# A change to a kernel

A Trainium2 kernel in raw Bass. Each change is traced through the code before it is run; then its result is given, and at the end why.

## The inputs

From the reference program:

~~~python
D_MODEL = 1024
BATCH = 1
SEQ = 1024
DEPTH = 2
DEC_BATCH = 8
DEC_SEQ = 8
PAST_LEN = 256
PAGE_SIZE = 128
N_A_LAYERS = DEPTH // 2
N_B_LAYERS = DEPTH - N_A_LAYERS
D_FF = 4 * D_MODEL
EPS = 1e-6
A_HEADS = 8
A_DK = D_MODEL // A_HEADS
A_DV = D_MODEL // A_HEADS
A_QK_W = A_HEADS * A_DK
A_V_W = A_HEADS * A_DV
A_CONV = 4
A_CHUNK = 64
A_CONV_W = 2 * A_QK_W + A_V_W
A_IN_W = A_CONV_W + A_V_W + 2 * A_HEADS
B_HEADS = 8
B_HD = D_MODEL // (2 * B_HEADS)
B_QK_W = B_HEADS * 2 * B_HD
B_V_W = B_HEADS * 2 * B_HD
ROPE_THETA = 500000.0
ROT_DIM = B_HD // 4
Q_BLOCK = 128
kernel_name = "yoco_gdn_diffattn_step"
~~~

The reference program's inputs, by name, type and shape:

~~~text
x_prompt: float32 [1, 1024, 1024]
x_sample: float32 [8, 8, 1024]
cache_k: float32 [20, 128, 8, 2, 64]
cache_v: float32 [20, 128, 8, 128]
page_table: int32 [8, 2]
state_delta: float32 [1, 8, 8, 128, 128]
state_conv: float32 [1, 8, 3, 3072]
ln_mix: float32 [2, 1024]
ln_mlp: float32 [2, 1024]
w_up: float32 [2, 1024, 4096]
w_down: float32 [2, 4096, 1024]
w_in_a: float32 [1, 1024, 4112]
conv_a: float32 [1, 4, 3072]
a_log: float32 [1, 8]
dt_bias: float32 [1, 8]
o_norm_a: float32 [1, 128]
w_out_a: float32 [1, 1024, 1024]
ln_kv: float32 [1024]
w_kv: float32 [1024, 2048]
k_norm: float32 [64]
w_q_b: float32 [1, 1024, 1024]
q_norm_b: float32 [1, 64]
lam_q1: float32 [1, 64]
lam_k1: float32 [1, 64]
lam_q2: float32 [1, 64]
lam_k2: float32 [1, 64]
subln_b: float32 [1, 128]
w_out_b: float32 [1, 1024, 1024]
~~~

## The kernel

This version passes the check below. Parts that the changes do not touch are left out, as marked.

~~~python
import math
import numpy as np
import concourse.bass as bass
from concourse import mybir
F32 = mybir.dt.float32
F32R = mybir.dt.float32r
BF16 = mybir.dt.bfloat16
I32 = mybir.dt.int32
ALU = mybir.AluOpType
ACT = mybir.ActivationFunctionType
AX = mybir.AxisListType
ds = bass.ds
P = 128
# ... lines 14 to 16 left out
NB, NQ = 8, 8
NS = NB * NQ
T = SEQ + NS
GRP = 364
TP = 3 * GRP
# ... lines 22 to 32 left out
B_HD = 64
ROT = B_HD // 4
# ... lines 35 to 39 left out
NEG = -1e30
def causal_mask():
    j, i = np.arange(P)[:, None], np.arange(P)[None, :]
    prompt = (i >= j).astype(np.float32)
    sample = ((i >= j) & (i // NQ == j // NQ)).astype(np.float32)
    return np.stack([prompt, prompt, prompt, sample], 1)
def level_masks():
    j, i = np.arange(P)[:, None], np.arange(P)[None, :]
    out = []
    for l in range(LV):
        b = 1 << l
        out.append(-((i // (2 * b) == j // (2 * b)) & (i % (2 * b) >= b) & (j % (2 * b) < b)).astype(np.float32))
    return np.stack(out, 1)
def rope_tables():
    pos = np.concatenate([np.arange(SEQ), np.tile(PAST + np.arange(NQ), NB), np.zeros(TP - T)]).astype(np.float32)
    inv = (np.float32(THETA) ** (-np.arange(0, ROT, 2, dtype=np.float32) / np.float32(ROT))).astype(np.float32)
    ang = inv[:, None] * pos[None, :]
    cos, sin = np.ones((P, TP), np.float32), np.zeros((P, TP), np.float32)
    for m in range(2):
        for half in range(2):
            r = slice(m * B_HD + half * ROT // 2, m * B_HD + (half + 1) * ROT // 2)
            cos[r], sin[r] = np.cos(ang), np.sin(ang)
    return np.stack([cos, sin], 1)
def rope_swap():
    r = np.zeros((P, P), np.float32)
    for m in range(2):
        for a in range(ROT // 2):
            one, two = m * B_HD + a, m * B_HD + ROT // 2 + a
# ... lines 68 to 71 left out
    def __init__(self, nc, name, per=1):
        self.sem, self.per = nc.alloc_semaphore(name), per
    def at(self, i, k=None):
        v = i * self.per + (self.per if k is None else k)
        return max(v, 0) if isinstance(v, int) else v
class Slab:
    def __init__(self, n0, per=0, j=0):
# ... lines 79 to 81 left out
        self.half = n0 // 2 + (per // 2) * j
def Next(s):
    n0, per, j = s.args
    return Slab(n0 + 1, per, j)
def program(nc, x_prompt, x_sample, cache_k, cache_v, page_table, state_delta, state_conv,
# ... lines 87 to 92 left out
    class Region:
        def __init__(self, at):
            self.at = at
        def tensor(self, name, shape, dt=F32):
            size = int(np.prod(shape[1:])) * (2 if dt == BF16 else 4)
            t = nc.alloc_sbuf_tensor_at(name, shape, dt, offset=base + self.at)
            self.at += (size + 31) // 32 * 32
            assert self.at <= top, (name, self.at, top)
            return t
    mem = Region(0)
# ... lines 103 to 119 left out
    PS = nc.alloc_psum_tensor("ps", [P, 8, 512], F32)
# ... lines 121 to 131 left out
    def scale_slab(pool, s, g):
        pool.wait_ge(w_dma[s.slot], 16 * s.half + 16)
# ... lines 134 to 146 left out
    def slab_products(s, bank, xh, xl, ks, chunks, cols=None, first=True, last=True):
        for k in ks:
            for t, (w, x) in enumerate(((WH, xh), (WH, xl), (WL, xh))):
# ... lines 150 to 161 left out
    mem = Region(work_at)
# ... lines 163 to 166 left out
    LROW = mem.tensor("lam_row", [1, 2, 2, B_HD])
    LPROD = mem.tensor("lam_prod", [1, 2, B_HD])
# ... lines 169 to 172 left out
    keep = Region(top - 12288)
# ... lines 174 to 204 left out
    def start_sync(sp):
        def const(dst, a, name):
            sp.dma_start(dst, nc.inline_tensor(np.ascontiguousarray(a), name).ap()).then_inc(c_in, 16)
        const(IDENT[:, :], np.eye(P, dtype=np.float32), "c_ident")
        xs = x_sample.rearrange("b q d -> (b q) d")
        for t in range(U):
            if t == 4:
                const(ONES[:, :], np.ones((P, P), np.float32), "c_ones")
                rows = [(0, ln_mix[0]), (8, ln_mix[1]), (16, ln_mlp[0]), (24, ln_mlp[1]), (32, ln_kv)]
                for r, v in rows:
# ... lines 215 to 217 left out
                for m in range(2):
                    c = slice(m * B_HD, (m + 1) * B_HD)
# ... lines 220 to 223 left out
                for n, v in enumerate((lam_q1, lam_k1, lam_q2, lam_k2)):
# ... lines 225 to 227 left out
                const(BM[:, :], np.repeat(np.eye(NB, dtype=np.float32), NQ, 0), "c_batch")
# ... lines 229 to 267 left out
    def start_scalar(act):
        exp_ln_set()
        for t in range(U):
# ... lines 271 to 279 left out
            for half in range(2):
                ins = nc.scalar.activation(XH[:, 4 * half:4 * half + 4, t * P:t * P + w],
                                           PS[:, b + half, :].rearrange("p (k c) -> p k c", k=4)[:, :, 0:w], ACT.Copy)
# ... lines 283 to 294 left out
    def start_vector(dve):
# ... lines 296 to 301 left out
        for t in range(U):
# ... lines 303 to 309 left out
            for half in range(2):
                c = (slice(None), slice(4 * half, 4 * half + 4), slice(t * P, t * P + w))
                ins = nc.vector.tensor_tensor(XL[c], PS[:, b + half, :].rearrange("p (k c) -> p k c", k=4)[:, :, 0:w],
# ... lines 313 to 323 left out
    mem = Region(work_at)
    RP = [mem.tensor(f"conv_in_prompt{i}", [P, TAPS - 1 + SEQ]) for i in range(2)]
    RS = [mem.tensor(f"conv_in_sample{i}", [P, NB, TAPS - 1 + NQ]) for i in range(2)]
# ... lines 327 to 350 left out
    SB8 = Region(a_lt).tensor("state_sample", [P, NB, P])
    SQ = Region(a_at).tensor("squares", [P, TP])
    EC = Region(a_t).tensor("exp_cg", [P, UW])
    WT = Region(a_t).tensor("w_t", [P, U, P])
    DT = Region(a_u).tensor("decay_t", [P, UW])
    KBT = Region(a_y).tensor("k_beta_t", [P, UW])
    UZ = Region(a_y).tensor("u_by_batch", [NS, NB, P])
    RN = Region(a_k).tensor("head_rstd", [P, TP])
    mem = Region(a_lt)
# ... lines 360 to 375 left out
    def gates_sync(sp):
# ... lines 377 to 382 left out
        bo = np.kron(np.eye(P // NQ), np.ones((NQ, NQ))).astype(np.float32)
        sp.dma_start(BO8[:, :], nc.inline_tensor(bo, "c_batch_ones").ap()).then_inc(gp, 16)
        bm = np.zeros((P, NB), np.float32)
        bm[:NS] = np.repeat(np.eye(NB, dtype=np.float32), NQ, 0)
# ... lines 387 to 392 left out
    def gates_tensor(pe):
# ... lines 394 to 396 left out
        for k in range(KC):
            for t, (w, x) in enumerate(((WBH, XH), (WBH, XL), (WBL, XH))):
# ... lines 399 to 534 left out
    def cols(u, n=1):
        return slice(u * P, (u + n) * P)
# ... lines 537 to 540 left out
    def b3(bank, n=3):
# ... lines 542 to 610 left out
    def delta_levels_tensor(pe, h):
        def half(r):
# ... lines 613 to 639 left out
        for r in range(NR):
            half(r)
# ... lines 642 to 672 left out
    def scan_sample_u(pe, h):
# ... lines 674 to 677 left out
        for b in range(NB):
            nc.tensor.matmul(PS[:, 3, b * NQ:(b + 1) * NQ], SB8[:, b, :], WT[:, last, b * NQ:(b + 1) * NQ],
                             start=(b == 0), stop=False, skip_group_check=True)
        mm = nc.tensor.matmul(PS[:, 3, 0:NS], VB[:, last, :], UI[:, last, 0:NS], start=False, stop=True,
                              skip_group_check=True)
        mm.then_inc(d_pu.sem, 1)
    def scan_sample_o(pe, h):
# ... lines 685 to 688 left out
        for b in range(NB):
            nc.tensor.matmul(PS[:, 3, b * NQ:(b + 1) * NQ], SB8[:, b, :],
                             QD[:, last * P + b * NQ:last * P + (b + 1) * NQ],
                             start=(b == 0), stop=False, skip_group_check=True)
        pe.wait_ge(d_uc.sem, d_uc.at(h))
        mm = nc.tensor.matmul(PS[:, 3, 0:NS], U8[:, :], ATT[0:NS, last, 0:NS], start=False, stop=True,
                              skip_group_check=True)
        mm.then_inc(d_po.sem, 1)
    def scan_sample_state(pe, h):
# ... lines 698 to 700 left out
        for half in range(2):
            mm = nc.tensor.matmul(PS[:, 5 - half, :], KD[0:NS, last, :], UZ[:, 4 * half:4 * half + 4, :],
# ... lines 703 to 850 left out
    def delta_main_vector(dve, h):
# ... lines 852 to 861 left out
        for G in range(NG):
            c = slice(G * GW, (G + 1) * GW)
# ... lines 864 to 896 left out
    def state_vector(dve, h, t):
# ... lines 898 to 908 left out
        for half in range(2):
            b = slice(4 * half, 4 * half + 4)
            nc.vector.tensor_tensor(SB8[:, b, :], SB8[:, b, :], PS[:, 5 - half, :].rearrange("p (b c) -> p b c", b=4),
                                    ALU.add).then_inc(d_st.sem, 1)
    def conv_tap(dve, h, g, s, w):
# ... lines 914 to 921 left out
        for out, src in ((QKV[s][:, 0:SEQ], RP[s % 2][:, w:w + SEQ]),
                         (QKV[s][:, SEQ:T].rearrange("p (b q) -> p b q", b=NB), RS[s % 2][:, :, w:w + NQ])):
# ... lines 924 to 928 left out
    def evacuate(dve, g, s):
# ... lines 930 to 946 left out
        nc.vector.tensor_tensor(q[:, :, o:o + NQ], PS[:, 2, r:r + NS].rearrange("p (b q) -> p b q", b=NB),
# ... lines 948 to 952 left out
        nc.vector.tensor_copy(TAIL[:, s, o:o + NB * o].rearrange("p (b w) -> p b w", b=NB),
                              q[:, :, NQ:NQ + o]).then_inc(a_ev.sem, 1)
# ... lines 955 to 1094 left out
    mem = Region(mix_at)
    OL = mem.tensor("mix_lo", [P, H, TP], F32R)
    mem = Region(mix_at)
    HID0 = [mem.tensor(f"hidden0_{n}", [P, 4, TP], F32R) for n in ("hi", "lo")]
    mem = Region(work_at)
# ... lines 1100 to 1104 left out
    YT = Region(work_at).tensor("y_rows", [P, 2, D])
    mem = Region(work_at)
    HID1 = [mem.tensor(f"hidden1_{n}", [P, 4, TP], F32R) for n in ("hi", "lo")]
    HID = [HID0, HID1]
    def flat(ap):
        return ap.rearrange("p a c -> p (a c)")
    def chunk(t, m):
        return t[:, m, :] if isinstance(m, int) else flat(t[:, ds(m, 1), :])
# ... lines 1113 to 1136 left out
        def tensor(self, pe):
            def body(j):
                for s in range(2):
                    n = self.slab(j, s)
                    pe.wait_ge(w_lo.sem, w_lo.at(n.n))
                    pe.wait_ge(self.free.sem, self.free.at(2 * j + s - 2))
                    for k in range(KC):
                        if isinstance(j, int) and s == 0:
                            pe.wait_ge(self.lo.sem, self.lo.at(k))
                        mm = slab_products(n, 3 * s, OH, OL, [k], KC)
                    mm.then_inc(w_used.sem, 1)
            body(0)
            with pe.Fori(1, KC // 2) as j:
                body(j)
# ... lines 1151 to 1202 left out
    class Mlp:
        def __init__(self, name, nb, layer, gain_col, before, next_gain, last):
            self.nb, self.layer, self.gain, self.next_gain, self.last = nb, layer, gain_col, next_gain, last
            self.before = before
            self.half = Steps(nc, name + "_down_half")
# ... lines 1208 to 1219 left out
        def steps(self, part, j):
            if part == "head":
                order, n, o, u, d, per = [("up", 0, 0)], 0, 0, 0, 0, (0, 0, 0, 0)
            elif part == "loop":
# ... lines 1224 to 1236 left out
            after = [x[0] for x in out[1:]] + ["next" if part == "tail" else "up"]
            return [(*x, a) for x, a in zip(out, after)]
        def run(self, eng, body):
            def part(name, j):
                for x in self.steps(name, j):
                    body(name, *x)
            part("head", 0)
            with eng.Fori(0, 3) as j:
                part("loop", j)
            part("tail", 0)
# ... lines 1247 to 1255 left out
        def sync(self, sp):
            def body(part, kind, g, par, s, n, o, op, u, up, d, after):
                if part != "head" or s >= 2:
                    self.load(sp, kind, g, s, n)
            self.run(sp, body)
        def tensor(self, pe):
            def body(part, kind, g, par, s, n, o, op, u, up, d, after):
                first = part == "head" and s == 0
                pe.wait_ge(w_lo.sem, w_lo.at(n.n))
                if kind == "up":
                    pe.wait_ge(self.free.sem, self.free.at(o - 2))
                    for k in range(KC):
                        if first:
                            self.before.x_ready(pe, k)
                        mm = slab_products(n, 3 * op, XH, XL, [k], KC)
                    mm.then_inc(w_used.sem, 1)
                    if first:
                        pe.wait_ge(self.before.sums.sem, self.before.sums.at(KC - 1))
                        for c in range(3):
                            if c == 2:
                                pe.wait_ge(self.rs.sem, self.rs.at(0, 1))
                            nc.tensor.matmul(PS[:, 6 + c % 2, 0:GRP], ONES[:, :], SQA[:, c * GRP:(c + 1) * GRP],
                                             start=True, stop=True).then_inc(self.ss.sem, 1)
                    return
                if s == 0:
                    pe.wait_ge(self.lo.sem, self.lo.at(4 * g + 3))
                for a in range(2):
                    pe.wait_ge(self.free.sem, self.free.at(o + a - 2))
                    mm = slab_products(n, 3 * ((op + a) % 2), HID[par][0], HID[par][1], range(4), 4,
                                       cols=slice(a * P, (a + 1) * P))
                    mm.then_inc(self.half.sem if a == 0 else w_used.sem, 1)
            self.run(pe, body)
        def scalar(self, act):
            def body(part, kind, g, par, s, n, o, op, u, up, d, after):
                if after != "next" or not self.last:
                    hi_slab(act, Next(n))
                if part == "head" and s == 0:
# ... lines 1293 to 1305 left out
                elif part == "tail" and g == 7 and not self.last:
# ... lines 1307 to 1313 left out
        def vector(self, dve):
            def body(part, kind, g, par, s, n, o, op, u, up, d, after):
                if after != "next" or not self.last:
                    lo_slab(dve, Next(n))
                if kind == "up":
                    dve.wait_ge(w_used.sem, w_used.at(n.n))
                    if part == "head" and s == 0:
# ... lines 1321 to 1325 left out
                for a in range(2):
                    m = 2 * s + a
                    if a == 0:
                        dve.wait_ge(self.half.sem, self.half.at(d))
                    else:
                        dve.wait_ge(w_used.sem, w_used.at(n.n))
                    if s == 0 and a == 0:
                        dve.wait_ge(self.free.sem, self.free.at(o, 0))
                    nc.vector.tensor_tensor(grouped(ACC[:, m, :]), banks(3 * ((op + a) % 2)), grouped(ACC[:, m, :]),
                                            ALU.add).then_inc(self.free.sem, 1)
                    if part == "tail" and g == 7 and not self.last:
                        if m == 0:
                            dve.wait_ge(self.rs.sem, self.rs.at(0))
                            nc.vector.memset(SQA[:, :], 0.0).then_inc(self.zero.sem, 1)
                        dve.wait_ge(self.xh.sem, self.xh.at(m))
                        nc.vector.tensor_tensor(XL[:, m, :], ACC[:, m, :], XH[:, m, :].bitcast(F32), ALU.subtract
                                                ).then_inc(self.xl.sem, 1)
            self.run(dve, body)
        def gpsimd(self, pool):
            def body(part, kind, g, par, s, n, o, op, u, up, d, after):
                if after != "next":
                    scale_slab(pool, Next(n), self.gain if after == "up" else None)
                elif not self.last:
                    scale_slab(pool, Next(n), self.next_gain)
                if kind == "up":
                    pool.wait_ge(self.hid.sem, self.hid.at(u))
                    nc.gpsimd.tensor_tensor(HID[par][1][:, s, :], TMP[up][:, :], HID[par][0][:, s, :].bitcast(F32),
                                            ALU.subtract).then_inc(self.lo.sem, 1)
                elif part == "tail" and g == 7 and not self.last:
                    for a in range(2):
                        m = 2 * s + a
                        pool.wait_ge(self.zero.sem, self.zero.at(0))
                        pool.wait_ge(self.sq.sem, self.sq.at(m))
                        pool.wait_ge(self.sums.sem, self.sums.at(m, 0))
                        nc.gpsimd.tensor_tensor(SQA[:, :], SQA[:, :], SQT[:, :], ALU.add).then_inc(self.sums.sem, 1)
            self.run(pool, body)
    N_OUT_A, N_MLP0, N_ATT, N_OUT_B, N_MLP1 = 32, 40, 104, 128, 136
    def delta_done(e):
        e.wait_ge(o_mu.sem, o_mu.at(H - 1))
        e.wait_ge(d_so, 32 * H)
        e.wait_ge(a_to, 32 * H)
    proj_a = Proj("out_a", N_OUT_A, w_out_a[0], delta_done, G_MLP0)
    mlp0 = Mlp("mlp0", N_MLP0, 0, G_MLP0, proj_a, G_KV, False)
    def att_done(e):
        e.wait_ge(b_mi.sem, b_mi.at(H - 1))
        e.wait_ge(b_ko, 32 * H)
        e.wait_ge(b_vo, 32 * H)
    proj_b = Proj("out_b", N_OUT_B, w_out_b[0], att_done, G_MLP1)
    mlp1 = Mlp("mlp1", N_MLP1, 1, G_MLP1, proj_b, None, True)
    mem = Region(work_at)
    COS = mem.tensor("rope_cos", [P, TP])
    SIN = mem.tensor("rope_sin", [P, TP])
    kq_at = mem.at
    KQ = [mem.tensor(f"{n}_roped", [P, TP]) for n in "kq"]
    RB = [mem.tensor(f"kqv_raw{i}", [P, TP]) for i in range(2)]
    sq_at = mem.at
    SQB = mem.tensor("kq_squared", [P, TP])
    RNB = mem.tensor("kq_rstd", [P, TP])
    SWS = Region(sq_at).tensor("swapped_sin", [P, TP])
    VT = mem.tensor("v_token", [P, U, P])
    KTM = mem.tensor("k_token", [P, U, P])
    PB = [mem.tensor(f"probs{i}", [P, 2, SEQ]) for i in range(1)]
    probs1_at = mem.at
    PB.append(mem.tensor("probs1", [P, 2, SEQ]))
    PT = [mem.tensor(f"probs_t{i}", [P, SEQ // P, P]) for i in range(2)]
    CP = mem.tensor("cache_pages", [P, NB * NPG, P])
    QZ = mem.tensor("q_by_batch", [P, NB * P + P])
    QF = mem.tensor("q_all_batches", [P, P])
    SPB = mem.tensor("sample_probs", [P, PAST + NS])
    CM = mem.tensor("combine", [P, NS])
    STK = mem.tensor("stacked_ident", [P, NS])
    PTS = mem.tensor("sample_probs_t", [P, 3, NS])
    OTB = [mem.tensor(f"o_tile{i}", [P, P]) for i in range(2)]
    SQO = [mem.tensor(f"o_tile_squared{i}", [P, P]) for i in range(2)]
    RNO = [mem.tensor(f"o_tile_rstd{i}", [P, P]) for i in range(2)]
    BO64 = mem.tensor("map_ones", [P, P])
    SWAP = mem.tensor("rope_swap", [P, P])
    IDB = mem.tensor("ident_bf16", [P, P], BF16)
    MDB = mem.tensor("diag_mask_bf16", [P, P], BF16)
    MSB = mem.tensor("sample_mask_bf16", [P, NS], BF16)
    SC = mem.tensor("softmax_scalars", [P, U, 5, 2])
    LC = mem.tensor("lam_by_map", [P, 1])
    PGT = mem.tensor("page_numbers", [1, NB * NPG], I32)
    MASKF = Region(kq_at).tensor("masks_f32", [P, P + NS])
    KCT = Region(probs1_at).tensor("cache_keys_t", [P, NB * NPG, P])
    NT = SEQ // P
    b_in = nc.alloc_semaphore("att_constants_in")
    b_sum = Steps(nc, "att_sum", 3)
    b_rs = Steps(nc, "att_rstd", 4)
    b_ct = Steps(nc, "att_constants_made")
    b_ev = Steps(nc, "kqv_out", 3)
    b_sq = Steps(nc, "kq_squares")
    b_pe = Steps(nc, "kq_sums", 3)
    b_ln = Steps(nc, "kq_rstd_steps", 4)
    b_nm = Steps(nc, "kq_normed")
    b_sw = Steps(nc, "kq_swapped", 3)
    b_t1 = Steps(nc, "kq_swapped_sin", 3)
    b_rp = Steps(nc, "kq_rope", 2)
    b_kin = nc.alloc_semaphore("cache_k_in")
    b_vin = nc.alloc_semaphore("cache_v_in")
    b_pt = Steps(nc, "cache_k_transposed", 4)
    b_pc = Steps(nc, "cache_k_copied", 4)
    b_kt = Steps(nc, "k_to_token", 3)
    b_kc = Steps(nc, "k_token_copied", 3)
    b_vt = Steps(nc, "v_to_token", 3)
    b_vc = Steps(nc, "v_token_copied", 3)
    b_ko = nc.alloc_semaphore("k_out")
    b_vo = nc.alloc_semaphore("v_out")
    b_qz = Steps(nc, "q_by_batch_made")
    b_ss = Steps(nc, "sample_scores")
    b_sv = Steps(nc, "sample_softmax", 5)
    b_se = Steps(nc, "sample_exp")
    b_sa = Steps(nc, "sample_combined")
    b_sc = Steps(nc, "sample_combined_copied")
    b_s = Steps(nc, "scores", 2 * NT)
    b_mx = Steps(nc, "score_max", 4 * NT)
    b_ex = Steps(nc, "score_exp", 2 * NT)
    b_av = Steps(nc, "probs_combined", 4 * NT)
    b_tt = Steps(nc, "probs_transposed", NT)
    b_tc = Steps(nc, "probs_t_copied", NT)
    b_pv = Steps(nc, "att_out", NT + 1)
    b_oc = Steps(nc, "att_out_copied", 2 * NT + 2)
    b_os = Steps(nc, "att_out_sum", NT + 1)
    b_on = Steps(nc, "att_out_rstd", 2 * NT + 2)
    b_mi = Steps(nc, "att_mix", NT + 1)
    NBC = 8
    SAMPLE_AT = 5
    def out_tile(p):
        return p if p < SAMPLE_AT else NT if p == SAMPLE_AT else p - 1
    def outputs_of_step(i):
        if i == 0:
            return []
        return [i - 1] if i <= SAMPLE_AT else [SAMPLE_AT, i] if i == SAMPLE_AT + 1 else [i]
    def att_slab(j, a, s):
        return Slab(N_ATT + 6 * j + 3 * a + s) if isinstance(j, int) else Slab(N_ATT + 3 * a + s, 6, j)
    def att_load(sp, j, a, s):
        src = w_q_b[0] if s == 1 else w_kv
        off = a * P + (D if s == 2 else 0)
        load_slab(sp, att_slab(j, a, s), src[:, ds(j * 2 * P + off, P)].rearrange("(k p) c -> p k c", p=P))
    def att_first_loads(sp):
        for s in range(2):
            att_load(sp, 0, 0, s)
    def over_heads(eng, body):
        body(0, 0, False)
        body(0, 1, False)
        with eng.Fori(1, H // 2 - 1) as j:
            body(j, 0, False)
            body(j, 1, False)
        body(H // 2 - 1, 0, False)
        body(H // 2 - 1, 1, True)
    def att_sync(sp):
        mlp0.x_ready(sp, KC - 1)
        sp.wait_ge(b_sum.sem, b_sum.at(0))
        tables = rope_tables()
        mask = np.zeros((P, P + NS), np.float32)
        q, k = np.arange(P)[:, None], np.arange(P)[None, :]
        mask[:, :P] = np.where(k > q, NEG, 0.0)
        q, k = (np.arange(P) % NS)[:, None], np.arange(NS)[None, :]
        mask[:, P:] = np.where((q // NQ == k // NQ) & (k % NQ <= q % NQ), 0.0, NEG)
        for dst, a, name in ((COS[:, :], tables[:, 0], "c_cos"), (SIN[:, :], tables[:, 1], "c_sin"),
                             (BO64[:, :], np.kron(np.eye(2), np.ones((B_HD, B_HD))), "c_map_ones"),
                             (SWAP[:, :], rope_swap(), "c_swap"),
                             (STK[:, :], np.concatenate([np.eye(NS)] * 2), "c_stack"),
                             (MASKF[:, :], mask, "c_masks")):
            sp.dma_start(dst, nc.inline_tensor(np.ascontiguousarray(a.astype(np.float32)), name).ap()).then_inc(b_in, 16)
        sp.dma_start(PGT[:, :], page_table.rearrange("b n -> (b n)").rearrange("(a n) -> a n", a=1)).then_inc(b_in, 16)
        sp.wait_ge(b_in, 16 * 7)
        def page(n):
            return ds(sp.value_load(PGT[0:1, n:n + 1], min_val=0, max_val=cache_k.shape[0] - 1), 1)
        def body(j, a, last):
            h = 2 * j + a
            att_load(sp, j, a, 2)
            for n in range(NB * NPG):
                number = page(n)
                if n == 0:
                    sp.wait_ge(b_pv.sem, b_pv.at(h - 1, SAMPLE_AT + 1))
                sp.dma_start(CP[:, n, :], cache_k[number, :, ds(h, 1), :, :].rearrange(
                    "a t b m d -> (a t b) (m d)")).then_inc(b_kin, 16)
            if last:
                proj_b.first_loads(sp)
            else:
                for s in range(2):
                    att_load(sp, j + a, 1 - a, s)
            for n in range(NB * NPG):
                number = page(n)
                if n == 0:
                    sp.wait_ge(b_pt.sem, b_pt.at(h))
                elif n == NB * NPG - 1:
                    sp.wait_ge(b_kc.sem, b_kc.at(h))
                sp.dma_start(CP[:, n, :], cache_v[number, :, ds(h, 1), :].rearrange(
                    "a t b d -> (a t b) d")).then_inc(b_vin, 16)
            cols_h = ds(h * P, P)
            sp.dma_start(k_prompt[0].rearrange("t h m d -> t (h m d)")[:, cols_h].rearrange("(u p) c -> p u c", p=P),
                         KTM[:, 0:NT, :]).then_inc(b_ko, 16)
            sp.dma_start(k_sample.rearrange("b q h m d -> (b q) (h m d)")[:, cols_h], KTM[0:NS, NT, :]).then_inc(b_ko, 16)
            sp.wait_ge(b_vc.sem, b_vc.at(h))
            sp.dma_start(v_prompt[0].rearrange("t h d -> t (h d)")[:, cols_h].rearrange("(u p) c -> p u c", p=P),
                         VT[:, 0:NT, :]).then_inc(b_vo, 16)
            sp.dma_start(v_sample.rearrange("b q h d -> (b q) (h d)")[:, cols_h], VT[0:NS, NT, :]).then_inc(b_vo, 16)
        over_heads(sp, body)
    def map_rows(m):
        return slice(m * B_HD, (m + 1) * B_HD)
    def kq_sums(pe, i):
        for c in range(3):
            if c == 0:
                pe.wait_ge(b_sq.sem, b_sq.at(i))
            if c == 2:
                pe.wait_ge(b_ln.sem, b_ln.at(i, 1))
            nc.tensor.matmul(PS[:, 6 + c % 2, 0:GRP], BO64[:, :], SQB[:, c * GRP:(c + 1) * GRP],
                             start=True, stop=True).then_inc(b_pe.sem, 1)
    def kq_swaps(pe, s, i):
        for c in range(3):
            if c == 0:
                pe.wait_ge(b_nm.sem, b_nm.at(i))
            if c == 2:
                pe.wait_ge(b_t1.sem, b_t1.at(i, 1))
            nc.tensor.matmul(PS[:, 6 + c % 2, 0:GRP], SWAP[:, :], RB[s][:, c * GRP:(c + 1) * GRP],
                             start=True, stop=True).then_inc(b_sw.sem, 1)
    def score_bank(i, m):
        return 2 * m + (i % 2 if i < 4 else 0)
    def score_row(i, m):
        b = score_bank(i, m)
# ... lines 1548 to 1569 stand in the diff
            pe.wait_ge(b_tc.sem, b_tc.at(h, i))
        else:
            pe.wait_ge(b_sc.sem, b_sc.at(h))
        for t in range(i + 1):
            mm = nc.tensor.transpose(PS[:, 4 + t // 4, (t % 4) * P:(t % 4 + 1) * P], PB[i % 2][:, 0, t * P:(t + 1) * P],
                                     IDENT[:, :])
        mm.then_inc(b_tt.sem, 1)
    def values(pe, h, p):
        i = out_tile(p)
        if p > 0:
            pe.wait_ge(b_oc.sem, b_oc.at(h, 2 * p))
        if i < NT:
            pe.wait_ge(b_tc.sem, b_tc.at(h, i + 1))
            for t in range(i + 1):
                mm = nc.tensor.matmul(PS[:, 6, 0:P], VT[:, t, :], PT[i % 2][:, t, :], start=(t == 0), stop=(t == i))
        else:
            pe.wait_ge(b_vin, 16 * NB * NPG * (h + 1))
            for n in range(NB * NPG):
                b = n // NPG
                nc.tensor.matmul(PS[:, 6, b * NQ:(b + 1) * NQ], CP[:, n, :], PTS[:, n % NPG, b * NQ:(b + 1) * NQ],
                                 start=(n == 0), stop=False, skip_group_check=True)
            mm = nc.tensor.matmul(PS[:, 6, 0:NS], VT[0:NS, NT, :], PTS[0:NS, 2, :], start=False, stop=True,
                                  skip_group_check=True)
        mm.then_inc(b_pv.sem, 1)
    def out_sum(pe, h, p):
        pe.wait_ge(b_oc.sem, b_oc.at(h, 2 * p + 2))
        if p > 0:
            pe.wait_ge(b_on.sem, b_on.at(h, 2 * p - 1))
        w = tile_width(out_tile(p))
        nc.tensor.matmul(PS[:, 7, 0:w], ONES[:, :], SQO[p % 2][:, 0:w], start=True, stop=True).then_inc(b_os.sem, 1)
    def att_tensor(pe):
        pe.wait_ge(mlp0.free.sem, mlp0.free.at(95))
        def body(j, a, last):
            h = 2 * j + a
            for s in range(3):
                n = att_slab(j, a, s)
                pe.wait_ge(w_lo.sem, w_lo.at(n.n))
                if s == 0:
                    pe.wait_ge(b_ex.sem, b_ex.at(h, 0))
                elif s == 1:
                    pe.wait_ge(b_tc.sem, b_tc.at(h, 0))
                    pe.wait_ge(b_on.sem, b_on.at(h, 0))
                else:
                    pe.wait_ge(b_ev.sem, b_ev.at(h, 1))
                for k in range(KC):
                    if isinstance(h, int) and h == 0 and s == 0:
                        mlp0.x_ready(pe, k)
                    mm = slab_products(n, 3 * (s % 2), XH, XL, [k], KC)
                    if s == 0 and not (isinstance(h, int) and h == 0):
                        if k == 1:
                            values(pe, h - 1, NT)
                            out_sum(pe, h - 1, NT - 1)
                        elif k == 3:
                            out_sum(pe, h - 1, NT)
                    if s > 0 and k == 2:
                        pe.wait_ge(b_ct.sem, b_ct.at(NBC - 1))
                        kq_sums(pe, 2 * h + s - 1)
                    if s > 0 and k == 5:
                        kq_swaps(pe, s - 1, 2 * h + s - 1)
                mm.then_inc(w_used.sem, 1)
                if isinstance(h, int) and h == 0 and s == 0:
                    pe.wait_ge(mlp0.sums.sem, mlp0.sums.at(KC - 1))
                    for c in range(3):
                        if c == 2:
                            pe.wait_ge(b_rs.sem, b_rs.at(0, 1))
                        nc.tensor.matmul(PS[:, 6 + c % 2, 0:GRP], ONES[:, :], SQA[:, c * GRP:(c + 1) * GRP],
                                         start=True, stop=True).then_inc(b_sum.sem, 1)
            pe.wait_ge(b_t1.sem, b_t1.at(2 * h + 1))
            pe.wait_ge(b_kin, 16 * NB * NPG * (h + 1))
# ... lines 1639 to 1644 left out
            for src, done, bank in ((KQ[0], b_kt, 3), (RB[0], b_vt, 0)):
# ... lines 1646 to 1664 left out
            nc.tensor.matmul(PS[:, 4, PAST:PAST + NS], QF[:, :], KQ[0][:, SEQ:T], start=True, stop=False)
            nc.tensor.matmul(PS[:, 4, PAST:PAST + NS], IDB[:, :], MSB[:, :], start=False, stop=True).then_inc(b_ss.sem, 1)
# ... lines 1667 to 1686 left out
    def att_scalar(act):
# ... lines 1688 to 1696 left out
        def body(j, a, last):
            h = 2 * j + a
            for s in range(2):
# ... lines 1700 to 1705 left out
                for c in range(3):
                    act.wait_ge(b_pe.sem, b_pe.at(i, c + 1))
                    nc.scalar.activation(RNB[:, c * GRP:(c + 1) * GRP], PS[:, 6 + c % 2, 0:GRP], ACT.Ln,
                                         scale=1.0 / B_HD, bias=EPS).then_inc(b_ln.sem, 1)
                act.wait_ge(b_ln.sem, b_ln.at(i, 3))
                nc.scalar.activation(RNB[:, :], RNB[:, :], ACT.Exp, scale=-0.5,
                                     bias=0.0 if s == 0 else -0.5 * math.log(B_HD)).then_inc(b_ln.sem, 1)
# ... lines 1713 to 1721 left out
                    act.wait_ge(b_pv.sem, b_pv.at(h, 0))
                for g in range(3):
                    act.wait_ge(ready.sem, ready.at(h, g + 1))
                    if g < 2:
                        nc.scalar.activation(dst[:, 3 * g:3 * g + 3, :], b3(src0 + g), ACT.Copy).then_inc(done.sem, 1)
                    else:
                        nc.scalar.activation(dst[:, 6:8, :], b3(src0 + g, 2), ACT.Copy)
                        nc.scalar.activation(dst[0:NS, 8, :], PS[0:NS, src0 + g, 2 * P:3 * P], ACT.Copy).then_inc(done.sem, 1)
            act.wait_ge(b_sv.sem, b_sv.at(h, 2))
            act.wait_ge(b_sa.sem, b_sa.at(h, 0))
            nc.scalar.activation(SPB[:, :], PS[:, 4, 0:PAST + NS], ACT.Exp, bias=SC[:, NT, 1, 0:1],
                                 accum_out=SC[:, NT, 2, 0:1]).then_inc(b_se.sem, 1)
            def exps(i):
                if i < 2:
                    act.wait_ge(b_tt.sem, b_tt.at(h, 0))
                    if i == 1:
                        act.wait_ge(b_ss.sem, b_ss.at(h))
                else:
                    act.wait_ge(b_tt.sem, b_tt.at(h, i - 1))
                for m in range(2):
                    act.wait_ge(b_mx.sem, b_mx.at(h, 4 * i + 2 * m + 2))
                    nc.scalar.activation(PB[i % 2][:, m, 0:(i + 1) * P], score_row(i, m),
                                         ACT.Exp, bias=SC[:, i, 1, m:m + 1], accum_out=SC[:, i, 2, m:m + 1]
                                         ).then_inc(b_ex.sem, 1)
            def probs_t(i):
                act.wait_ge(b_tt.sem, b_tt.at(h, i + 1))
                if i < 2:
                    act.wait_ge(b_pv.sem, b_pv.at(h, 0))
                else:
                    act.wait_ge(b_pv.sem, b_pv.at(h, i - 1 if i - 2 < SAMPLE_AT else i))
                dst = PT[i % 2][:, 0:i + 1, :].rearrange("p t c -> p (t c)")
                src = PS[:, 4:6, :].rearrange("p b c -> p (b c)")[:, 0:(i + 1) * P]
                nc.scalar.activation(dst, src, ACT.Copy).then_inc(b_tc.sem, 1)
            def out(p):
                w = tile_width(out_tile(p))
                act.wait_ge(b_pv.sem, b_pv.at(h, p + 1))
                act.wait_ge(b_mi.sem, b_mi.at(h, max(p - 1, 0)))
                act.wait_ge(b_os.sem, b_os.at(h, max(p - 1, 0)))
                nc.scalar.activation(OTB[p % 2][:, 0:w], PS[:, 6, 0:w], ACT.Copy).then_inc(b_oc.sem, 1)
                nc.scalar.activation(SQO[p % 2][:, 0:w], PS[:, 6, 0:w], ACT.Square).then_inc(b_oc.sem, 1)
            def out_rstd(p):
                w = tile_width(out_tile(p))
                act.wait_ge(b_os.sem, b_os.at(h, p + 1))
                nc.scalar.activation(RNO[p % 2][:, 0:w], PS[:, 7, 0:w], ACT.Ln, scale=2.0 ** -64 / P,
                                     bias=EPS * 2.0 ** -64).then_inc(b_on.sem, 1)
                act.wait_ge(b_on.sem, b_on.at(h, 2 * p + 1))
                nc.scalar.activation(RNO[p % 2][:, 0:w], RNO[p % 2][:, 0:w], ACT.Exp, scale=-0.5,
                                     bias=math.log(1.0 - LAM_INIT) - 32 * math.log(2.0)).then_inc(b_on.sem, 1)
            exps(0)
            act.wait_ge(b_sa.sem, b_sa.at(h))
            act.wait_ge(b_pv.sem, b_pv.at(h, 0))
            nc.scalar.activation(PTS[:, 0:2, :].rearrange("p n c -> p (n c)"), PS[:, 5, 0:2 * NS], ACT.Copy)
            nc.scalar.activation(PTS[0:NS, 2, :], PS[0:NS, 5, 2 * NS:3 * NS], ACT.Copy).then_inc(b_sc.sem, 1)
            for i in range(NT):
                if i + 1 < NT:
                    exps(i + 1)
                probs_t(i)
                for p in outputs_of_step(i):
                    out(p)
                    if p > 0:
                        out_rstd(p - 1)
            out(NT)
            out_rstd(NT - 1)
            out_rstd(NT)
        over_heads(act, body)
    def att_vector(dve):
        def constants():
            dve.wait_ge(b_in, 16 * 7)
            nc.vector.memset(MIX[:, :, T:TP], 0.0).then_inc(b_ct.sem, 1)
            nc.vector.memset(QZ[:, :], 0.0).then_inc(b_ct.sem, 1)
            nc.vector.memset(QF[:, :], 0.0).then_inc(b_ct.sem, 1)
            nc.vector.tensor_copy(IDB[:, :], IDENT[:, :]).then_inc(b_ct.sem, 1)
            nc.vector.tensor_copy(MDB[:, :], MASKF[:, 0:P]).then_inc(b_ct.sem, 1)
            nc.vector.tensor_copy(MSB[:, :], MASKF[:, P:P + NS]).then_inc(b_ct.sem, 1)
            nc.vector.tensor_copy(LC[0:NS, :], ONES[0:NS, 0:1]).then_inc(b_ct.sem, 1)
            nc.vector.tensor_copy(LC[NS:P, :], LAM[NS:P, 0:1]).then_inc(b_ct.sem, 1)
            dve.wait_ge(b_ct.sem, b_ct.at(NBC - 1))
        def body(j, a, last):
            h = 2 * j + a
            lo_slab(dve, Next(att_slab(j, a, 0)))
            for s in range(2):
                i = 2 * h + s
                dve.wait_ge(w_used.sem, w_used.at(att_slab(j, a, s).n))
                if s == 0:
                    dve.wait_ge(b_vt.sem, b_vt.at(h, 0))
                else:
                    dve.wait_ge(b_rp.sem, b_rp.at(i - 2))
                if isinstance(h, int) and h == 0 and s == 0:
                    dve.wait_ge(b_rs.sem, b_rs.at(0))
                nc.vector.tensor_tensor(grouped(RB[s][:, :]), banks(3 * s), grouped(RSTD[:, :]), ALU.mult
                                        ).then_inc(b_ev.sem, 1)
                if isinstance(h, int) and h == 0 and s == 0:
                    constants()
                dve.wait_ge(b_ln.sem, b_ln.at(i))
                dve.wait_ge(b_ev.sem, b_ev.at(h, s + 1))
                col = C_KNORM if s == 0 else C_QNORM
                nc.vector.scalar_tensor_tensor(RB[s][:, :], RB[s][:, :], PAR[:, col:col + 1], RNB[:, :], ALU.mult,
                                               ALU.mult).then_inc(b_nm.sem, 1)
                lo_slab(dve, Next(att_slab(j, a, s + 1)))
                dve.wait_ge(b_rp.sem, b_rp.at(i, 0))
                for c in range(3):
                    dve.wait_ge(b_sw.sem, b_sw.at(i, c + 1))
                    nc.vector.tensor_tensor(SWS[:, c * GRP:(c + 1) * GRP], PS[:, 6 + c % 2, 0:GRP],
                                            SIN[:, c * GRP:(c + 1) * GRP], ALU.mult).then_inc(b_t1.sem, 1)
            dve.wait_ge(w_used.sem, w_used.at(att_slab(j, a, 2).n))
            dve.wait_ge(b_rp.sem, b_rp.at(2 * h, 1))
            nc.vector.tensor_tensor(grouped(RB[0][:, :]), banks(0), grouped(RSTD[:, :]), ALU.mult).then_inc(b_ev.sem, 1)
            dve.wait_ge(b_rp.sem, b_rp.at(2 * h + 1))
            dve.wait_ge(b_ss.sem, b_ss.at(h, 0))
            for m in range(2):
                r = map_rows(m)
                q = KQ[1][r, SEQ:T]
                nc.vector.tensor_copy(QF[r, m * NS:(m + 1) * NS], q)
                ins = nc.vector.tensor_copy(
                    QZ[r, 0:NB * (P + NQ)].rearrange("p (b c) -> p b c", b=NB)[:, :, m * NS:m * NS + NQ],
                    q.rearrange("p (b q) -> p b q", b=NB))
            ins.then_inc(b_qz.sem, 1)
            def maxima(i):
                for m in range(2):
                    dve.wait_ge(b_s.sem, b_s.at(h, 2 * i + m + 1))
                    nc.vector.tensor_reduce(SC[:, i, 0, m:m + 1], score_row(i, m), AX.X, ALU.max).then_inc(b_mx.sem, 1)
                    dve.wait_ge(b_mx.sem, b_mx.at(h, 4 * i + 2 * m + 1))
                    nc.vector.tensor_scalar(SC[:, i, 1, m:m + 1], SC[:, i, 0, m:m + 1], -1.0, None, ALU.mult
                                            ).then_inc(b_mx.sem, 1)
            def combine(i):
                dve.wait_ge(b_ex.sem, b_ex.at(h, 2 * i + 2))
                p = PB[i % 2]
                n = (i + 1) * P
                nc.vector.reciprocal(SC[:, i, 3, :], SC[:, i, 2, :]).then_inc(b_av.sem, 1)
                dve.wait_ge(b_av.sem, b_av.at(h, 4 * i + 1))
                nc.vector.tensor_scalar(SC[:, i, 4, 0:1], SC[:, i, 3, 1:2], LAM[:, 0:1], None, ALU.mult).then_inc(b_av.sem, 1)
                nc.vector.tensor_scalar(p[:, 0, 0:n], p[:, 0, 0:n], SC[:, i, 3, 0:1], None, ALU.mult).then_inc(b_av.sem, 1)
                dve.wait_ge(b_av.sem, b_av.at(h, 4 * i + 3))
                nc.vector.scalar_tensor_tensor(p[:, 0, 0:n], p[:, 1, 0:n], SC[:, i, 4, 0:1], p[:, 0, 0:n], ALU.mult,
                                               ALU.add).then_inc(b_av.sem, 1)
            def mix(p):
                i = out_tile(p)
                w = tile_width(i)
                dve.wait_ge(b_on.sem, b_on.at(h, 2 * p + 2))
                o = MIX[:, ds(h, 1), i * P:i * P + w].rearrange("p a c -> p (a c)") if not isinstance(h, int) else \
                    MIX[:, h, i * P:i * P + w]
                nc.vector.scalar_tensor_tensor(o, OTB[p % 2][:, 0:w], PAR[:, C_SUBLN:C_SUBLN + 1], RNO[p % 2][:, 0:w],
                                               ALU.mult, ALU.mult).then_inc(b_mi.sem, 1)
            dve.wait_ge(b_ss.sem, b_ss.at(h))
            nc.vector.tensor_reduce(SC[:, NT, 0, 0:1], PS[:, 4, 0:PAST + NS], AX.X, ALU.max).then_inc(b_sv.sem, 1)
            dve.wait_ge(b_sv.sem, b_sv.at(h, 1))
            nc.vector.tensor_scalar(SC[:, NT, 1, 0:1], SC[:, NT, 0, 0:1], -1.0, None, ALU.mult).then_inc(b_sv.sem, 1)
# ... lines 1869 to 1886 left out
    def att_gpsimd(pool):
        def body(j, a, last):
# ... lines 1889 to 1891 left out
            for s in range(2):
# ... lines 1893 to 1895 left out
                pool.wait_ge(b_s.sem, b_s.at(h, 0))
                nc.gpsimd.tensor_tensor(KQ[s][:, :], RB[s][:, :], COS[:, :], ALU.mult).then_inc(b_rp.sem, 1)
                pool.wait_ge(b_t1.sem, b_t1.at(i))
                pool.wait_ge(b_rp.sem, b_rp.at(i, 1))
                nc.gpsimd.tensor_tensor(KQ[s][:, :], KQ[s][:, :], SWS[:, :], ALU.add).then_inc(b_rp.sem, 1)
# ... lines 1901 to 1926 left out
    def result_copy(eng, copy, half):
        for t in range(U):
# ... lines 1929 to 1932 left out
            copy(YT[0:w, t % 2, half * 512:(half + 1) * 512], PS[0:w, 4 * (t % 2) + half, :]).then_inc(y_cp[half].sem, 1)
# ... lines 1934 to 1992 left out
_OUTS = [(1, SEQ, D), (NB, NQ, D), (1, SEQ, H, 2, B_HD), (1, SEQ, H, 2 * B_HD), (NB, NQ, H, 2, B_HD),
         (NB, NQ, H, 2 * B_HD), (1, 1, H, DH, DH), (1, NB, H, DH, DH), (1, 1, TAPS - 1, CONVW),
         (1, NB, TAPS - 1, CONVW)]
def kernel(**inputs):
# ... lines 1997 to 2000 left out
    for name in _INS:
        a = np.ascontiguousarray(inputs[name])
        arrays[f"in_{name}"] = a
        args.append(nc.dram_tensor(f"in_{name}", a.shape, mybir.dt.from_np(a.dtype), kind="ExternalInput").ap())
    for i, shape in enumerate(_OUTS):
# ... lines 2006 to 2009 left out
~~~

## The check

Each version is built for the chip and then run in the instruction-level simulator with its race detector on. The run must end, and the outputs must be finite and agree with the reference within bounds. A version can fail by a data race, a semaphore race, a deadlock, NaN or inf, wrong values, a read of memory that it has not written, or a refusal by the build. The simulator fills memory that was never written with NaN and refuses most reads of bytes that still belong to an earlier tile.

## Change 1, to the kernel above

~~~diff
--- before.py
+++ after.py
@@ -1548,22 +1548,29 @@
         return PS[:, b, 0:(i + 1) * P] if i < 4 else \
             PS[:, b:b + 2, :].rearrange("p b c -> p (b c)")[:, 0:(i + 1) * P]
     def scores(pe, h, i):
+        d = slice((i % 4) * P, (i % 4 + 1) * P)
+        queries = [KQ[1][map_rows(m), i * P:(i + 1) * P] for m in range(2)]
         for m in range(2):
-            q = KQ[1][map_rows(m), i * P:(i + 1) * P]
             if 2 <= i < 4:
                 pe.wait_ge(b_ex.sem, b_ex.at(h, 2 * (i - 2) + m + 1))
             elif i >= 4:
                 pe.wait_ge(b_ex.sem, b_ex.at(h, 2 * (i - 1) + m + 1))
-            for c in range(i // 4 + 1):
-                n = min(i * P - 512 * c, 512)
-                if n > 0:
-                    nc.tensor.matmul(PS[:, score_bank(i, m) + c, 0:n], q, KQ[0][map_rows(m), 512 * c:512 * c + n],
-                                     start=True, stop=True)
-            d = slice((i % 4) * P, (i % 4 + 1) * P)
-            nc.tensor.matmul(PS[:, score_bank(i, m) + i // 4, d], q, KQ[0][map_rows(m), i * P:(i + 1) * P],
+        for c in range(i // 4 + 1):
+            n = min(i * P - 512 * c, 512)
+            if n > 0:
+                for m in range(2):
+                    nc.tensor.matmul(PS[:, score_bank(i, m) + c, 0:n], queries[m],
+                                     KQ[0][map_rows(m), 512 * c:512 * c + n], start=True, stop=True)
+        for m in range(2):
+            nc.tensor.matmul(PS[:, score_bank(i, m) + i // 4, d], queries[m], KQ[0][map_rows(m), i * P:(i + 1) * P],
                              start=True, stop=False)
-            nc.tensor.matmul(PS[:, score_bank(i, m) + i // 4, d], IDB[:, :], MDB[:, :], start=False, stop=True
-                             ).then_inc(b_s.sem, 1)
+        for half in range(2):
+            for m in range(2):
+                r = map_rows((m + half) % 2)
+                mm = nc.tensor.matmul(PS[:, score_bank(i, m) + i // 4, d], IDB[r, :], MDB[r, :],
+                                      start=False, stop=half == 1)
+                if half == 1:
+                    mm.then_inc(b_s.sem, 1)
     def probs_transpose(pe, h, i):
         pe.wait_ge(b_av.sem, b_av.at(h, 4 * i + 4))
         if i > 0:
~~~

### Trace

1. The diff has one hunk, inside `scores(pe, h, i)`.
- `d` and `queries` are hoisted: the same slices of `KQ[1]`, shape [64, 128] each.
- Both `b_ex` waits (m = 0, 1) now stand before any matmul.
- The off-diagonal matmuls run with c outside and m inside; the banks are `score_bank(i, m) + c`.
- The two diagonal matmuls (`start=True, stop=False`) are issued back to back, into banks `score_bank(i, m) + i // 4`.
- The mask matmul `IDB[:, :]`, `MDB[:, :]` becomes four matmuls with 64 rows, `IDB[r, :]`, `MDB[r, :]`; `b_s` is incremented by the two with `half == 1`.

2. Banks, from `2 * m + (i % 2 if i < 4 else 0)`.
- i = 0: m0 bank 0, m1 bank 2, n = 0, diagonal in columns 0:128 only.
- i = 1: banks 1 and 3, n = 128, d = 128:256.
- i = 4: c = 0 writes banks 0 and 2 with n = 512; c = 1 has n = 0; diagonal in banks 1 and 3, d = 0:128.
- i = 7: c = 0 banks 0 and 2 (512 columns); c = 1 banks 1 and 3 (n = 384); diagonal in banks 1 and 3, d = 384:512.
The maps m = 0 and m = 1 never share a bank.

3. Can the hoisted waits deadlock? At i = 4 the waits are `b_ex.at(h, 7)` and `b_ex.at(h, 8)`, the two exps of tile 3. Those wait on `b_mx`, which waits on `b_s.at(h, 2 * i + m + 1)` of tile 3, and on `b_tt.at(h, 2)`. The old code met the same second wait inside the same call, after only matmuls for tile 4, map 0. The question is whether the exp of tile 3, map 1 depends on those. ScalarE issues `exps(i + 1)` in order, so `exps(3)` precedes `exps(4)`. VectorE's `maxima(3)` needs only increments 7 and 8 of `b_s`. The order of the calls on VectorE and TensorE is left out; no printed line makes the wait depend on tile 4. The waits are the same values, only earlier.

4. Semaphore counts. `b_s = Steps(nc, "scores", 2 * NT)`: two increments per tile, m = 0 first, then m = 1, as before. Increment 2i + 1 sits on (half 1, m 0), the last write to map 0's banks; increment 2i + 2 on (half 1, m 1). The Trainium skill, "TensorE: Matmul & The Clock Gate", states that matmuls start and end in program order, so each increment covers the earlier writes to its banks. After increment 2i + 1, VectorE reads banks 0 and 1 while TensorE still writes bank 2 or 3: different banks.

5. Values. (half 0, m 0): r = rows 0:64. (half 0, m 1): rows 64:128. (half 1, m 0): rows 64:128. (half 1, m 1): rows 0:64. Each map gets both halves. `IDB[0:64, :]` transposed times `MDB[0:64, :]` gives mask rows 0:64 and zeros in rows 64:128; the other half fills the rest. The sum equals the full mask. The products are 1 × NEG or 0 × NEG, all finite; each element receives NEG at most once.

6. Written-bits. Each diagonal matmul has 128 output columns of `queries[m]`, so all four quadrants, and `start=True` clears its bank's bits, then sets those of d. The other map's `start=True` falls in a different bank and clears nothing here. The off-diagonal data in the same bank loses its bits but keeps its data, and nothing accumulates on it. Both mask halves add where the bits are set. Two groups are open at once, in banks 1 and 3 for i = 7, each closed by its own `stop`.

7. Operands. `IDB[64:128, :]` and `MDB[64:128, :]` both start at partition 64, a legal tile row; both are BF16 in SBUF; K = 64, M = 128, N = 128. They are written by `tensor_copy(IDB[:, :], IDENT[:, :])` and `tensor_copy(MDB[:, :], MASKF[:, 0:P])` over all partitions, and TensorE passes `pe.wait_ge(b_ct.sem, b_ct.at(NBC - 1))` earlier in the head. No new space is taken.

8. Neighbours on TensorE. The tail of one call, for i = 1, with row tile and bank:
- A: diagonal m0, rows 0:64, bank 1
- B: diagonal m1, rows 64:128, bank 3
- C: mask, rows 0:64, bank 1
- D: mask, rows 64:128, bank 3
- E: mask, rows 64:128, bank 1
- F: mask, rows 0:64, bank 3
Adjacent matmuls always target different banks. But C and E write columns 128:256 of bank 1 from different row tiles of the same 64-row tiling, and so do D and F in bank 3. In the old code each bank saw one 64-row tile only, plus one full 128-row matmul.

9. Does anything order E after C completes? No `wait_ge` stands between them, and C carries no increment. The Trainium skill, "PSUM — Partial Sum Buffer", states that different row tiles may not access one bank at the same time, that software must synchronise them, and that two such writes raise the collision error or give wrong sums. Program order of start and end does not forbid overlap: matmuls on different row groups run concurrently, starting a few nanoseconds apart.

10. Does D shield E? E uses rows 64:128, as D does, so on the array E must follow D's use of those rows, and D started after C with the same N = 128. Likewise F follows C on rows 0:64, but F against D in bank 3 has only E between them: F needs rows 0:64, free once C has streamed, and it starts right after E starts. E starts as D's streaming ends, while D's results may still be draining into bank 3. So the separation rests on pipeline timing, and no semaphore provides it. The Trainium skill does not say that an intervening matmul on the same rows makes the earlier writer complete. The pairs C–E and D–F remain unordered writes to one bank and quadrant from different row tiles.

11. Across calls. Tile i + 1 for i < 3 uses the other bank pair; reuse of a bank is behind the `b_ex` waits, which follow the exp read and thus the earlier matmuls. That closes.

12. Weighing. Counts, values, bits, operands and waits hold. The open item is steps 8 to 10: it arises at head 0, tile 0, in banks 0 and 2, on every schedule, since the instruction stream has no wait there. A pass would need the race detector to accept queue order, or the intervening matmul, as separation between row tiles. The forecast is a PSUM bank conflict between the two mask halves, reported as a data race.

Verdict before the run: it fails with a data race (chance of passing: 40 in 100).

### Result

The version failed with a data race.

~~~text
PsumBankConflict: PSUM bank conflict (core 0): PE WRITE(ps) and the earlier PE WRITE(ps) both use PSUM bank 0, partitions 0-31, and nothing orders them: the earlier instruction is PE instruction #10265 and engine PE is only synchronized with PE instructions through #10252. PSUM collision: two Tensor Engine matmuls from different row tiles (stationary operands at SBUF partitions 0 and 64, tiling mode 64x128) write the same PSUM bank quadrant (partitions 0-127 and 0-127) without ordering. The PE array runs different row tiles of one tiling mode concurrently; on trn2 this is NRT error 1004 (PSUM_COLLISION) at 4 or more fp32 columns per matmul and silently wrong sums at 1-2 columns.
Prior Instruction I-9819 :  PE Matmult out=[dt.float32@ps_set:[[4096, 128], [1, 128]]] in=[dt.bfloat16@diag_mask_bf16_178_set:[[128, 64], [1, 128]], dt.bfloat16@ident_bf16_177_set:[[128, 64], [1, 128]]] start_tensor_calc=False stop_tensor_calc=False tile_size=(64, 128) tile_position=(0, 0) 
Current Instruction I-9821 :  PE Matmult out=[dt.float32@ps_set:[[4096, 128], [1, 128]]] in=[dt.bfloat16@diag_mask_bf16_178_set+8192:[[128, 64], [1, 128]], dt.bfloat16@ident_bf16_177_set+8192:[[128, 64], [1, 128]]] start_tensor_calc=False stop_tensor_calc=True tile_size=(64, 128) tile_position=(64, 0)  update:S[scores]++1
~~~

## Trying a fix

Step 9 found this fault. PE #10265 (I-9819, tile_position (0, 0)) is C and I-9821, tile_position (64, 0), is E, both in bank 0; PE is synchronized only through #10252. The split mask is the faulty part; one full-row mask matmul per map removes the second row tile.

~~~diff
--- before.py
+++ after.py
@@ -1565,11 +1565,7 @@
             nc.tensor.matmul(PS[:, score_bank(i, m) + i // 4, d], queries[m], KQ[0][map_rows(m), i * P:(i + 1) * P],
                              start=True, stop=False)
-        for half in range(2):
-            for m in range(2):
-                r = map_rows((m + half) % 2)
-                mm = nc.tensor.matmul(PS[:, score_bank(i, m) + i // 4, d], IDB[r, :], MDB[r, :],
-                                      start=False, stop=half == 1)
-                if half == 1:
-                    mm.then_inc(b_s.sem, 1)
+        for m in range(2):
+            nc.tensor.matmul(PS[:, score_bank(i, m) + i // 4, d], IDB[:, :], MDB[:, :], start=False, stop=True
+                             ).then_inc(b_s.sem, 1)
     def probs_transpose(pe, h, i):
         pe.wait_ge(b_av.sem, b_av.at(h, 4 * i + 4))
~~~

Each bank again sees one 64-row tile and then a 128-row matmul, the pairing that passed before the change, while the score and diagonal matmuls of the two maps stay interleaved in separate banks. b_s still rises twice per tile, map 0 first, and the mask is added once. No semaphore or space is added. What remains is a second fault hidden behind this one, from the hoisted waits or the new order, and steps 3 and 11 find none. Chance of passing: 95 in 100.

The patched version passed the check.

The run confirms that one full 128-row mask matmul per map removes the conflict; the patched version was not run on a chip. It cures the fault without added ordering. It gives up the split into 64-row mask halves and keeps the hoisted waits and the interleaved score and diagonal matmuls. "Each bank again sees one 64-row tile and then a 128-row matmul" is false from i = 4: banks 0 and 2 then receive no mask.

## Why change 1 failed

The rule comes from the message and from the Trainium skill, "PSUM — Partial Sum Buffer": row tiles of one tiling mode run concurrently, and software must order their writes to one bank and quadrant. Before the change the mask was one 128-row matmul, so within `scores` each bank saw a single 64-row tile.

A chip is exposed too: the skill page reports error 1004 for such writes from 4 fp32 columns up, and these have 128. This exact sequence was not run on a chip.

The trace in hindsight. Steps 8 and 9 decided it, and they hold: pair C–E is the reported pair, met in bank 0 as step 12 placed it.

Step 10 omits the cross-tile pairs A–E and B–F and, where an off-diagonal matmul shares the bank (as at i = 1), its pair with E or F. Those and D–F are not reported, and the patched version has none of them. The pipeline timing in step 10 was a guess; the result settles only that the checker takes neither queue order nor the intervening matmul as ordering.

Step 3 rested on left-out call order, and step 11 on left-out waits for tiles 0 and 1. The patched version keeps the hoisted `b_ex` waits and ends in the simulator.

To carry over. When a 128-row matmul is split into 64-row pieces, list the operand start partition and PSUM bank of every matmul in the sequence. Writes to one bank and quadrant from different row tiles of one tiling mode need a wait or an explicit drain between them, or operands and outputs placed so that each quadrant of a bank is fed from one row tile. Where neither is at hand, leave the 128-row matmul whole.
